# A change to a kernel

A Trainium2 kernel in Tile. Each change is traced through the code before it is run; then its result is given, and at the end why.

## The inputs

From the reference program:

~~~python
D_MODEL = 1024
BATCH = 1
SEQ = 512
DEPTH = 2
DEC_BATCH = 1
DEC_SEQ = 64
PAST_LEN = 1024
CHUNK = 64
EPS = 1e-6
GLA_HEADS = 4
GLA_KEY_DIM = D_MODEL // 2
GLA_VALUE_DIM = D_MODEL
GLA_DK = GLA_KEY_DIM // GLA_HEADS
GLA_DV = GLA_VALUE_DIM // GLA_HEADS
GLA_GATE_RANK = 16
GLA_GATE_NORM = 16.0
SSD_INNER = 2 * D_MODEL
SSD_HEADDIM = 64
SSD_HEADS = SSD_INNER // SSD_HEADDIM
SSD_GROUPS = 4
SSD_DSTATE = 128
CONV_WIDTH = 4
SSD_CONV_DIM = SSD_INNER + 2 * SSD_GROUPS * SSD_DSTATE
N_BRANCH = 2
IN_SPLITS = (GLA_KEY_DIM, GLA_KEY_DIM, GLA_VALUE_DIM, GLA_VALUE_DIM, GLA_GATE_RANK,
             SSD_INNER, SSD_CONV_DIM, SSD_HEADS, N_BRANCH * D_MODEL)
D_IN_PROJ = sum(IN_SPLITS)
PEER_HEADS = 8
PEER_NKEYS = 128
PEER_EXPERTS = PEER_NKEYS * PEER_NKEYS
PEER_DQ = 256
PEER_TOPK = 16
PEER_TOKEN_BLOCK = 128
kernel_name = "hybrid_gla_ssd_peer_streaming_step"
~~~

The reference program's inputs, by name, type and shape:

~~~text
x_prompt: float32 [1, 512, 1024]
x_sample: float32 [1, 64, 1024]
state_gla: float32 [2, 1, 4, 128, 256]
state_ssd: float32 [2, 1, 32, 64, 128]
state_conv: float32 [2, 1, 3, 3072]
c_prompt: float32 [1, 1024]
c_sample: float32 [1, 1024]
w_ada: float32 [2, 1024, 6144]
b_ada: float32 [2, 6144]
norm1_w: float32 [2, 1024]
w_in: float32 [2, 1024, 10288]
gla_gk_w2: float32 [2, 16, 512]
gla_gk_b: float32 [2, 512]
gla_norm_w: float32 [2, 256]
gla_proj: float32 [2, 1024, 1024]
ssd_conv_w: float32 [2, 4, 3072]
ssd_conv_b: float32 [2, 3072]
ssd_dt_bias: float32 [2, 32]
ssd_A_log: float32 [2, 32]
ssd_D: float32 [2, 32]
ssd_norm_w: float32 [2, 2048]
ssd_proj: float32 [2, 2048, 1024]
w_out: float32 [2, 1024, 1024]
norm2_w: float32 [2, 1024]
peer_wq: float32 [2, 1024, 2048]
peer_keys1: float32 [2, 8, 128, 128]
peer_keys2: float32 [2, 8, 128, 128]
peer_u: float32 [2, 16384, 1024]
peer_v: float32 [2, 16384, 1024]
final_norm_w: float32 [1024]
~~~

## The kernel

This version passes the check below. Parts that the changes do not touch are left out, as marked.

~~~python
import math
from contextlib import ExitStack
import concourse.bass as bass
import concourse.tile as tile
from concourse import mybir
from concourse._compat import with_exitstack
F32 = mybir.dt.float32
F32R = mybir.dt.float32r
I32 = mybir.dt.int32
U32 = mybir.dt.uint32
AF = mybir.ActivationFunctionType
ALU = mybir.AluOpType
PSUM = bass.MemoryType.PSUM
DRAM = bass.MemoryType.DRAM
P = 128
L = 2
D = 1024
KB = 8
NS = 64
NP = 512
T = NS + NP
HT = T // 2
EPS = 1e-6
TILES = [(0, NS)] + [(NS + P * i, P) for i in range(NP // P)]
NBLK = 128
EB = 128
GT = 128
TD = T - GT
QTILES = [(TD, GT)] + [(P * i, min(P, TD - P * i)) for i in range((TD + P - 1) // P)]
TG = 64
NG = TD // TG
SB = 2
NB1 = 62
GC = 0.5
G0 = 4
# ... lines 36 to 41 stand in the diff
               ("gnw", 2), ("snw", 16), ("Dc", 16), ("prev", 72), ("fw", 8)):
    SM[_n] = (_off, _off + _w)
    _off += _w
NSM = _off
class Weights:
    def __init__(self, nc, raw, parts, raw_bufs, lead):
        self.nc, self.raw, self.parts = nc, raw, parts
        self.items, self.rt, self.sp = [], {}, {}
        self.nd = self.ns = 0
# ... lines 51 to 67 stand in the diff
    def _split(self, i):
        a, pool, tag = self.items[i]
        pool = pool if pool is self.parts else pool[0]
        w = a.shape[-1]
        r = self.rt.pop(i)
        hi = pool.tile([P, w], F32R, name=f"{tag}hi{i}", tag=tag + "hi")
        lo = pool.tile([P, w], F32R, name=f"{tag}lo{i}", tag=tag + "lo")
        self.nc.scalar.activation(hi, r, AF.Copy)
        self.nc.gpsimd.tensor_tensor(lo, r, hi.bitcast(F32), op=ALU.subtract)
        self.sp[i] = (hi, lo)
    def advance(self, upto):
        while self.ns < min(upto, self.stop, len(self.items)):
            while self.nd <= self.ns:
                self._load(self.nd)
# ... lines 82 to 93 stand in the diff
        for s in st:
            s[2] += s[1]
            while s[3] and s[2] >= 1.0:
                s[2] -= 1.0
                s[3] = next(s[0], None) is not None
    if drain:
        for s in st:
            for _ in s[0]:
                pass
def pace(main, side):
    a = b = 0.0
    for t in main:
        a += t
        while b <= a:
            t = next(side, None)
            if t is None:
                return
            b += t
    for _ in side:
        pass
# ... lines 114 to 117 left out
def hybrid_kernel(ctx, tc, A, O):
    nc = tc.nc
    PE, DV, AC, PO = nc.tensor, nc.vector, nc.scalar, nc.gpsimd
# ... lines 121 to 124 left out
    rawp = pool("rawp", 3)
    wp = pool("wp", 2)
# ... lines 127 to 129 left out
    def ppt(name):
        return pp.tile([P, 2, 512], F32, name=name, tag="pp")
    def pat(name):
        return pa.tile([P, 512], F32, name=name, tag="pa")
    def halves(ap):
        return ap.rearrange("p (a b) -> p a b", a=2)
    iod = cst.tile([P, P], F32, name="iod")
    PO.iota(iod, pattern=[[1, P]], base=0, channel_multiplier=-1, allow_small_or_imprecise_dtypes=True)
    iota = cst.tile([P, P], F32, name="iota")
    PO.iota(iota, pattern=[[1, P]], base=0, channel_multiplier=0, allow_small_or_imprecise_dtypes=True)
# ... lines 140 to 150 left out
    DV.tensor_reduce(sel, ident.rearrange("p (g c) -> p c g", g=4)[:, 0:2, :], axis=mybir.AxisListType.X,
                     op=ALU.add)
    xs_dram = dram.tile([P, KB, T], F32, name="xs_dram")
    g_dram = [dram.tile([NG, P, P, TG], F32, name=f"g_dram{l}") for l in range(L)]
    a_dram = [dram.tile([NB1, P, TD], F32, name=f"a_dram{l}") for l in range(L)]
    W = Weights(nc, rawp, wp, 3, 1)
    def rstd_of(tp, sums, n, eps, name, tags=("rs_v", "rs_r"), bufs=1):
        v = tp.tile([P, T], F32, name=name + "v", tag=tags[0], bufs=bufs)
        for c, ps in sums:
            DV.tensor_scalar(v[:, c], ps, 1.0 / n, eps, op0=ALU.mult, op1=ALU.add)
        r = tp.tile([P, T], F32, name=name + "r", tag=tags[1], bufs=bufs)
# ... lines 162 to 164 left out
        DV.scalar_tensor_tensor(r, v, 1.5, r, op0=ALU.add, op1=ALU.mult)
        return r
    H2 = [slice(0, HT), slice(HT, T)]
    class SumSq:
        def __init__(self, tp, nb, name, tag="sq", bufs=2):
            self.tp, self.nb, self.name, self.tag, self.bufs = tp, nb, name, tag, bufs
            self.ps = [pat(f"{name}{a}") for a in range(2)]
            self.i, self.pend = 0, None
        def square(self, blk):
            sq = self.tp.tile([P, T], F32, name=f"{self.name}q{self.i}", tag=self.tag, bufs=self.bufs)
            AC.activation(sq, blk, AF.Square)
            self.pend = sq
        def more(self, blk):
            sq = self.tp.tile([P, T], F32, name=f"{self.name}m{self.i}", tag=self.tag, bufs=self.bufs)
            AC.activation(sq, blk, AF.Square)
            PO.tensor_add(self.pend, self.pend, sq)
        def mm(self):
            if self.pend is None:
                return
            for a in range(2):
                PE.matmul(self.ps[a][:, :HT], ones, self.pend[:, H2[a]], start=self.i == 0, stop=self.i == self.nb - 1)
            self.i += 1
            self.pend = None
        def sums(self):
# ... lines 189 to 195 stand in the diff
        def scale(k):
            if k < KB:
                t_ = tp.tile([P, T], F32, name=f"{name}t{k}", tag=tags[0], bufs=nb)
                (PO if k % 3 == 1 else DV).tensor_mul(t_, x[:, k, :], r)
                ts[k] = t_
        for k in range(nb - 1):
            scale(k)
        for k in range(KB):
            t_ = ts.pop(k)
            f = (fp or tp).tile([P, T], F32, name=f"{name}f{k}", tag=tags[1], bufs=2)
            for s, c in STR:
                AC.activation(f[:, c], t_[:, c], AF.Identity, scale=sc[:, k, s:s + 1], bias=sh[:, k, s:s + 1])
# ... lines 208 to 216 stand in the diff
        return sm[l][:, a:b]
    def cond_setup():
        c = cst.tile([P, KB, 2], F32, name="adac")
        nc.scalar.dma_start(c, A["cT"].rearrange("p (k s) -> p k s", s=2))
        for l in range(L):
            s_ = cst.tile([P, NSM], F32, name=f"sm{l}")
            nc.scalar.dma_start(s_, A["small"][l])
            sm.append(s_)
            mods.append(cst.tile([P, 48, 2], F32, name=f"mod{l}"))
        th = cst.tile([P, KB, 2], F32, name="adath")
        AC.activation(th, c, AF.Tanh, scale=0.5)
        DV.tensor_scalar(th, th, 0.5, 0.5, op0=ALU.mult, op1=ALU.add)
        cp = cst.tile([P, KB, 32], F32, name="adacp")
        DV.memset(cp, 0.0)
        DV.tensor_mul(cp[:, :, 0:2], th, c)
        silc.append(cp)
        for l in range(L):
            for n in ("convw", "convb", "gnw"):
                DV.tensor_scalar(smc(l, n), smc(l, n), 0.5, None, op0=ALU.mult)
    def ada_gen(tp, l, chunks, bufs):
# ... lines 237 to 239 left out
        def load(i):
            if i < len(todo):
                n, kh = todo[i]
                w = tp.tile([P, 4, 512], F32, name=f"adaw{l}_{n}_{kh}", tag="adaw", bufs=bufs)
                nc.sync.dma_start(w, A["w_ada"][l, n, :, 4 * kh:4 * kh + 4, :])
# ... lines 245 to 248 left out
        for i, (n, kh) in enumerate(todo):
            if kh == 0:
                ps = pat(f"adaps{l}_{n}")
            load(i + bufs - 1)
            w = wt_.pop(i)
            for g in range(4):
                PE.matmul(ps[32 * g:32 * g + 32, :], cp[:, 4 * kh + g, :], w[:, g, :], start=kh == 0,
# ... lines 256 to 259 left out
            r = tp.tile([P, 512], F32, name=f"adar{l}_{n}", tag="adar", bufs=1)
            AC.activation(r, ps, AF.Copy)
            yield 1
            mp = pat(f"adamp{l}_{n}")
            for j in range(4):
                PE.matmul(mp[:, 2 * j:2 * j + 2], r[:, j * P:(j + 1) * P], sel, start=True, stop=True)
            b = slice(4 * n, 4 * n + 4)
            DV.tensor_tensor(m[:, b, :], mp[:, :8].rearrange("p (b s) -> p b s", s=2),
                             smc(l, "b_ada")[:, b].unsqueeze(2).to_broadcast([P, 4, 2]), op=ALU.add)
            for c0, nm in ((2, "n1w"), (8, "n2w")):
                if n in (c0, c0 + 1):
                    o = 4 * (n - c0)
                    DV.scalar_tensor_tensor(m[:, b, :], m[:, b, :], 1.0,
                                            smc(l, nm)[:, o:o + 4].unsqueeze(2).to_broadcast([P, 4, 2]),
                                            op0=ALU.add, op1=ALU.mult)
            if n in (4, 5):
                DV.tensor_scalar(m[:, b, :], m[:, b, :], 0.5, None, op0=ALU.mult)
            yield 1
    def mixer(l, x, r):
# ... lines 279 to 291 stand in the diff
                x = tp.tile([P, KB, T], F32, name=f"x{l}")
                for k in range(KB):
                    nc.sync.dma_start(x[:, k, :], A["xT"][:, k, :])
                ss = SumSq(tp, KB, "x0s")
                for k in range(KB):
                    ss.square(x[:, k, :])
                    ss.mm()
# ... lines 299 to 305 stand in the diff
            xh, xl = src or (hh, hl)
            hi, lo = nxt()
            ps = ppt(f"pj{l}_{cur[0]}")
            for k in range(nk):
                ws = slice(k * mcols, (k + 1) * mcols)
                for j, (w, xx) in enumerate(((hi, xh), (hi, xl), (lo, xh))):
                    for a in range(2):
                        PE.matmul(ps[:mcols, a, :HT], w[:, ws], xx[:, k, H2[a]],
                                  start=k == 0 and j == 0, stop=k == nk - 1 and j == 2)
                if k % 2 == 1 and k < nk - 1:
                    yield 1
            evac(ps)
            yield 1
        mst = ExitStack()
        bg = mst.enter_context(tc.tile_pool(name=f"bg{l}", bufs=1))
        def big(name, slot):
            return bg.tile([P, KB, T], F32, name=f"{name}{l}", tag=f"big{slot}")
        pfp = mst.enter_context(tc.tile_pool(name=f"pf{l}", bufs=2))
        sst = ExitStack()
        sg = sst.enter_context(tc.tile_pool(name=f"sg{l}", bufs=1))
        wk = sst.enter_context(tc.tile_pool(name=f"wk{l}", bufs=2))
        qk = big("qk", 0)
# ... lines 328 to 334 left out
        o_ = slice(32, 64)
        gl = dts[0:16, 1, :]
        xx, de, du, dl = (dts[o_, i, :] for i in range(4))
        dcol = sg.tile([64, 2], F32, name="dcol")
        na = sg.tile([64, 1], F32, name="na")
        gw = sg.tile([16, 512], F32, name="gw", tag="Ss")
        nc.scalar.dma_start(dcol[o_, :], A["dtA"][l])
        nc.scalar.dma_start(gw, A["gkw"][l])
        rst = wk.tile([P, T], F32, name="rst", tag="ext")
        DV.memset(rst, 1.0)
        for c0, n in TILES:
            DV.memset(rst[:, c0:c0 + 1], 0.0)
        att_sb = []
        for i in range(2):
            t_ = sg.tile([P, 4, P], F32, name=f"att{i}")
# ... lines 350 to 357 stand in the diff
            yield 1
            for h in range(4):
                pg = [pat(f"pg{l}_{h}_{a}") for a in range(2)]
                for a in range(2):
                    PE.matmul(pg[a][:, :HT], gw[:, h * P:(h + 1) * P], gl[:, H2[a]], start=True, stop=True)
                    DV.tensor_scalar(u[h][:, H2[a]], pg[a][:, :HT], gkb[:, h:h + 1], -1.0, op0=ALU.add, op1=ALU.mult)
                DV.scalar_tensor_tensor(e[h], u[h], -1.0, u[h], op0=ALU.mult, op1=ALU.max)
                yield 1
            DV.scalar_tensor_tensor(de, xx, -1.0, xx, op0=ALU.mult, op1=ALU.max)
            AC.activation(de, de, AF.Exp, scale=-1.0)
            for h in range(4):
                AC.activation(e[h], e[h], AF.Exp, scale=-1.0)
            AC.activation(na[o_], dcol[o_, 1:2], AF.Exp)
            DV.tensor_scalar(na[o_], na[o_], -1.0, None, op0=ALU.mult)
            DV.tensor_scalar(du, de, 1.0, None, op0=ALU.add)
            yield 1
            AC.activation(dl, du, AF.Ln)
            for h in range(4):
                AC.activation(e[h], e[h], AF.Ln, bias=1.0)
# ... lines 377 to 383 left out
            DV.scalar_tensor_tensor(xx, xx, 0.0, dl, op0=ALU.max, op1=ALU.add)
            DV.tensor_scalar(dl, xx, na[o_], None, op0=ALU.mult)
            yield 1
            for h in range(4):
                DV.scalar_tensor_tensor(u[h], u[h], 0.0, e[h], op0=ALU.max, op1=ALU.add)
                DV.tensor_tensor_scan(bp[:, h, :], rst, u[h], 0.0, op0=ALU.mult, op1=ALU.add)
                yield 1
            for t, (c0, n) in enumerate(TILES):
                pt = pat(f"dtp{l}_{t}")
                PE.transpose(pt[:n, 0:32], xx[:, c0:c0 + n], ident[o_, 32:64])
                PE.transpose(pt[:n, 32:64], dl[:, c0:c0 + n], ident[o_, 32:64])
# ... lines 395 to 397 left out
            for t, (c0, n) in enumerate(TILES):
                pt = pat(f"dtq{l}_{t}")
                PE.matmul(pt[:n, 0:32], ugt[:n, :n], datok[:n, t, :], start=True, stop=True)
                PE.matmul(pt[:, 32:64], ones[:n, :], datok[:n, t, :], start=True, stop=True)
# ... lines 402 to 405 left out
        vt = big("v", 1)[:, 0:8, :].rearrange("p k t -> p (k t)")[:, 0:4 * D].rearrange("p (t c) -> p t c", t=4)
        vs = sg.tile([NS, D], F32, name="vs", tag="Ss")
# ... lines 408 to 410 left out
        def v_evac(ps, b):
            f = pfp.tile([P, T], F32, name=f"vf{b}", tag="pf")
            AC.activation(halves(f), ps[:, :, :HT], AF.Copy)
            pend.append((b, f))
        def v_tr():
            while pend:
                b, f = pend.pop()
                pt, pu = pat(f"vp{l}_{b}"), pat(f"vu{l}_{b}")
                PE.transpose(pu[:NS, :P], f[:, 0:NS], ident)
                for t in range(4):
                    c0 = TILES[t + 1][0]
                    PE.transpose(pt[:, t * P:(t + 1) * P], f[:, c0:c0 + P], ident)
# ... lines 423 to 429 stand in the diff
                for i, _ in enumerate(proj(lambda ps: v_evac(ps, b))):
                    if i == 1:
                        v_tr()
                    yield 1
        cvo = sg.tile([P, 24, 2, 3], F32, name="cvo")
        def conv(ps, cb, dst):
            w, bb, pv = smc(l, "convw"), smc(l, "convb"), smc(l, "prev")
# ... lines 437 to 439 left out
            AC.activation(ext[:, 3:NS + 3], ps[:, 0, 0:NS], AF.Copy)
            AC.activation(ext[:, NS + 6:HT + 6], ps[:, 0, NS:HT], AF.Copy)
            AC.activation(ext[:, HT + 6:T + 6], ps[:, 1, :HT], AF.Copy)
# ... lines 443 to 447 left out
            def tap(i):
                if i == 0:
                    DV.tensor_scalar(c, ext[:, 0:N], w[:, 4 * cb:4 * cb + 1], bb[:, cb:cb + 1],
                                     op0=ALU.mult, op1=ALU.add)
                else:
                    DV.scalar_tensor_tensor(c, ext[:, i:i + N], w[:, 4 * cb + i:4 * cb + i + 1], c,
                                            op0=ALU.mult, op1=ALU.add)
# ... lines 455 to 457 left out
            def fin():
                DV.scalar_tensor_tensor(dst[:, 0:NS], th[:, 0:NS], 1.0, c[:, 0:NS], op0=ALU.add, op1=ALU.mult)
                DV.scalar_tensor_tensor(dst[:, NS:T], th[:, NS + 3:N], 1.0, c[:, NS + 3:N], op0=ALU.add, op1=ALU.mult)
            cq.extend([lambda: (tap(0), tap(1)), lambda: tap(2), act, fin])
        cq = []
        def conv_gen(hf, xs, bc):
            for i in range(12):
                cb = (16 + 2 * hf + i) if i < 2 else (20 + 2 * hf + i - 2) if i < 4 else 8 * hf + i - 4
                dst = bc[:, i, :] if i < 4 else xs[:, i - 4, :]
                it = proj(lambda ps: conv(ps, cb, dst))
                while True:
                    if cq:
                        cq.pop(0)()
                    if next(it, None) is None:
                        break
                    yield 1
            while cq:
                cq.pop(0)()
        def gla_gen():
            S = sg.tile([P, 4, 256], F32, name="Sg")
            nc.scalar.dma_start(S, A["sgla"][l])
            pr = {}
            def prep(t):
                c0, n = TILES[t]
                cs = slice(c0, c0 + n)
# ... lines 483 to 486 left out
                def ex(src, sc, j):
                    e = wk.tile([P, 4, P], F32, name=f"ge{t}_{j}", tag="wt")[:, :, :n]
                    AC.activation(e, src, AF.Exp, scale=sc)
# ... lines 490 to 561 left out
        def ssd_gen(hf, xs, bc):
# ... lines 563 to 599 left out
            for t, (c0, n) in enumerate(TILES):
# ... lines 601 to 625 left out
                def inter(g):
# ... lines 627 to 629 left out
                    pe = pat(f"pe{l}{hf}_{t}_{g}").rearrange("p (b i) -> p b i", b=4)
                    yt = pat(f"yt{l}{hf}_{t}_{g}").rearrange("p (b i) -> p b i", b=4)
                    for b in range(4):
                        PE.matmul(yt[:, b, :n], S[:, 8 * g + 2 * b:8 * g + 2 * b + 2, :].rearrange("p h e -> p (h e)"),
                                  bc[:, 2 + g, cs], start=True, stop=True)
                    for b in range(4):
                        PE.matmul(pe[:, b, :n], ab[:n, 2 * b:2 * b + 2, :].rearrange("p h e -> p (h e)"),
# ... lines 637 to 642 left out
                def y_out(g, yi, yy):
                    if yy is not None:
                        DV.tensor_add(yy[:, :, :n], yy[:, :, :n], yi[:, :, :n])
                        yi = yy
                    for b in range(4):
                        xb = xs[:, 4 * g + b, cs]
                        c = 8 * hf + 4 * g + b
                        DV.scalar_tensor_tensor(xb, xb, Dc[:, c:c + 1], yi[:, b, :n], op0=ALU.mult, op1=ALU.add)
                def state(g):
                    ds = pat(f"sds{l}{hf}_{t}_{g}").rearrange("p (h e) -> p h e", h=8)
                    PE.matmul(ds.rearrange("p h e -> p (h e)"), bt[:n, g, :],
# ... lines 654 to 662 left out
                for g in range(2):
# ... lines 664 to 670 left out
                    yi = pat(f"yi{l}{hf}_{t}_{g}").rearrange("p (b i) -> p b i", b=4)
# ... lines 672 to 678 left out
                    yield 1
                if t == 0 or t == 4:
                    nc.sync.dma_start(O["ssd"][l, 0 if t == 0 else 1, hf], S)
        def gate_evac(ps, y, b):
            th = pfp.tile([P, T], F32, name=f"gth{cur[0]}", tag="pf")
            AC.activation(halves(th), ps[:, :, :HT], AF.Tanh, scale=0.5)
            DV.scalar_tensor_tensor(halves(th), halves(th), 1.0, ps[:, :, :HT], op0=ALU.add, op1=ALU.mult)
            DV.tensor_mul(y[:, b, :], y[:, b, :], th)
# ... lines 687 to 694 stand in the diff
        xs0 = big("xs0_", 2)
        weave(conv_gen(0, xs0, bc0), (gla_gen(), 11 / 46))
        bc1 = sg.tile([P, 4, T], F32, name="bc1", tag="small9_0")
        xs1 = big("xs1_", 1)
        weave(conv_gen(1, xs1, bc1), (ssd_gen(0, xs0, bc0), 31 / 46), (gla_norm(), 12 / 40))
        weave(chain(gate_gen(qk), gate_gen(xs0)), (ssd_gen(1, xs1, bc1), 31 / 62))
        nc.sync.dma_start(O["conv"][l], cvo.rearrange("p a b c -> p (a b c)"))
        sst.close()
        mg = mst.enter_context(tc.tile_pool(name=f"mg{l}", bufs=1))
        def parts(name):
            return (mg.tile([P, KB, T], F32R, name=name + "hi", tag="phi"),
                    mg.tile([P, KB, T], F32R, name=name + "lo", tag="plo"))
        def split(dst, y, b):
            AC.activation(dst[0][:, b, :], y, AF.Copy)
# ... lines 709 to 713 left out
        def norm_gen(xs, hf):
            for g in range(2):
                ss = SumSq(mg, 1, f"sn{l}_{hf}{g}", "ssq")
# ... lines 717 to 719 left out
                r = rstd_of(mg, ss.sums(), 512.0, 4 * EPS, f"sr{hf}{g}")
# ... lines 721 to 726 left out
        oT = parts("oT")
        weave(gate_gen(xs1), (chain(split_gen(oT, qk), norm_gen(xs0, 0)), 22 / 31))
        def sig_gen(src, out):
            for b in range(8):
                th = [None]
                def ev(ps):
                    th[0] = pfp.tile([P, T], F32, name=f"sg{cur[0]}", tag="pf")
                    AC.activation(halves(th[0]), ps[:, :, :HT], AF.Tanh, scale=0.5)
                yield from proj(ev)
                yield from proj(lambda ps: out(b, th[0], ps), src)
        mm = big("m", 0)
        def out_a(b, th, ps):
            DV.scalar_tensor_tensor(halves(mm[:, b, :]), halves(th), 1.0, ps[:, :, :HT], op0=ALU.add, op1=ALU.mult)
        ex = []
        if l == 0:
            ex = [(chain(ada_gen(mg, 0, range(4, 12), 3), ada_gen(mg, 1, range(12), 3)), 82 / 158)]
        side = ex
        weave(sig_gen(oT, out_a), (norm_gen(xs1, 1), 14 / 50), *side, drain=False)
        y0 = parts("y0T")
        for _ in split_gen(y0, xs0):
            pass
        brb = big("brb", 2)
        def sp_gen():
            for b in range(8):
                yield from proj(lambda ps: AC.activation(halves(brb[:, b, :]), ps[:, :, :HT], AF.Copy), y0)
        weave(sp_gen(), *side, drain=False)
        y1 = parts("y1T")
        for _ in split_gen(y1, xs1):
            pass
        x = big("xr", 1)
        nc.sync.dma_start(x, xsrc)
        def out_b(b, th, ps):
            DV.tensor_tensor(halves(brb[:, b, :]), halves(brb[:, b, :]), ps[:, :, :HT], op=ALU.add)
            DV.scalar_tensor_tensor(brb[:, b, :], th, 1.0, brb[:, b, :], op0=ALU.add, op1=ALU.mult)
            DV.tensor_add(mm[:, b, :], mm[:, b, :], brb[:, b, :])
        weave(sig_gen(y1, out_b), *side)
        mT = parts("mT")
        for _ in split_gen(mT, mm):
            pass
        ss = SumSq(mg, KB, f"n2s{l}", "ssq")
        def x_out(ps, b):
            for a, c, s in ((0, slice(0, NS), 0), (0, slice(NS, HT), 1), (1, slice(HT, T), 1)):
                pc = slice(c.start - a * HT, c.stop - a * HT)
                DV.scalar_tensor_tensor(x[:, b, c], ps[:, a, pc], ga1[:, b, s:s + 1], x[:, b, c],
                                        op0=ALU.mult, op1=ALU.add)
            ss.mm()
            ss.square(x[:, b, :])
        for b in range(8):
# ... lines 775 to 780 stand in the diff
            PE.transpose(hps[k // 4][:, (k % 4) * P:(k % 4 + 1) * P], f[:, TD:T], ident)
# ... lines 782 to 791 stand in the diff
        ub, vb = {}, {}
        AH = NB1
        for i in range(AH):
            ub[i] = W.add([A["uT"][l, i]])
        un = AH
        for sb in range(EB // SB):
            for i in range(SB * sb, SB * sb + SB):
                vb[i] = W.add([A["v"][l, i]], vpl, "v")
            if SB * sb >= NB1 - 2 * SB:
                for i in range(un, min(un + SB, EB)):
# ... lines 802 to 807 stand in the diff
        gidx = hp.tile([P, P], I32, name=f"gidx{l}", tag="gidx")
        gw = hp.tile([P, P], F32, name=f"gw{l}", tag="gw")
        agp = [up, 3]
        ag = {}
        def u_gen(b):
            hi, lo = W.get(ub[b])
            ps = pat(f"u{l}_{b}")
            for k in range(KB):
                ws = slice(k * P, (k + 1) * P)
                for j, (w, x) in enumerate(((hi, hh), (hi, hl), (lo, hh))):
                    PE.matmul(ps[:, :TD], w[:, ws], x[:, k, :TD], start=k == 0 and j == 0, stop=k == KB - 1 and j == 2)
                if k % 2 == 1 and k < KB - 1:
# ... lines 820 to 827 left out
        def gather_u():
            for j in range(P):
                g = gp.tile([P, D], F32, name=f"gu{j}", tag="g")
                PO.indirect_dma_start(out=g, out_offset=None, in_=A["u"],
# ... lines 832 to 839 left out
        def dot(j):
            g = gts.pop(j)
            DV.scalar_tensor_tensor(g, g, 1.0, h2t, op0=ALU.mult, op1=ALU.mult, accum_out=act[:, j:j + 1])
        def gather_v():
            AC.activation(act, act, AF.Gelu)
            DV.tensor_mul(gw, gw, act)
            for j in range(P):
                g = gp.tile([P, D], F32, name=f"gv{j}", tag="g")
                PO.indirect_dma_start(out=g, out_offset=None, in_=A["v"].rearrange("l b e d -> (l b e) d"),
# ... lines 849 to 856 left out
            for i in range(2):
                ps = pat(f"gt{l}_{i}")
                for b in range(4):
                    PE.transpose(ps[:, b * P:(b + 1) * P], gacc[:, (4 * i + b) * P:(4 * i + b + 1) * P], ident)
                AC.activation(acc[:, 4 * i:4 * i + 4, TD:T], ps.rearrange("p (b t) -> p b t", b=4), AF.Copy)
            yield 1
        def vadd(j):
            g = gts.pop(j)
            if j == 0:
                DV.tensor_scalar(gacc, g, gw[:, 0:1], None, op0=ALU.mult)
            else:
                DV.scalar_tensor_tensor(gacc, g, gw[:, j:j + 1], gacc, op0=ALU.mult, op1=ALU.add)
        st = ExitStack()
        t1 = st.enter_context(tc.tile_pool(name=f"pk{l}", bufs=1))
        keys = t1.tile([P, 16, P], F32, name="keys")
        nc.scalar.dma_start(keys, A["keys"][l])
        NQ = len(QTILES)
        s = t1.tile([P, NQ, 16, P], F32, name="s")
        v = t1.tile([P, NQ, 16, 16], F32, name="tv")
        ix = t1.tile([P, NQ, 16, 16], U32, name="tix")
        ixf = t1.tile([P, NQ, 8, 2, 16], F32, name="tixf")
        for ti, (c0, n) in enumerate(QTILES):
            if n < P:
                PO.memset(v[n:, ti], 0.0)
                PO.memset(ixf[n:, ti], 0.0)
# ... lines 882 to 888 stand in the diff
                b, qT = sc_q.pop(0)
                for t0 in range(0, NQ, 4):
                    ps = pat(f"sc{l}_{b}_{t0}")
                    for ti in range(t0, min(t0 + 4, NQ)):
                        c0, n = QTILES[ti]
                        PE.matmul(ps[:n, (ti - t0) * P:(ti - t0 + 1) * P], qT[:, c0:c0 + n], keys[:, b, :],
                                  start=True, stop=True)
                    n = min(QTILES[ti][1] for ti in range(t0, min(t0 + 4, NQ)))
                    w = min(4, NQ - t0)
                    AC.activation(s[:n, t0:t0 + w, b, :], ps[:n, :w * P].rearrange("p (t k) -> p t k", t=w), AF.Copy)
                tk_q.append(b)
        def top1():
            while tk_q:
                b = tk_q.pop(0)
                for ti, (c0, n) in enumerate(QTILES):
                    sb_ = s[:n, ti, b, :]
                    for j in range(2):
                        js = slice(8 * j, 8 * j + 8)
                        DV.max(v[:n, ti, b, js], sb_)
                        DV.max_index(ix[:n, ti, b, js], v[:n, ti, b, js], sb_)
# ... lines 909 to 922 stand in the diff
                        top1()
                wq_evac(ps, b)
        wq_gen()
        def top2_gen():
            yield 2.5
            scores()
            yield 2.5
# ... lines 930 to 933 left out
            for ti, (c0, n) in enumerate(QTILES):
# ... lines 935 to 939 left out
            for eng, dst, src in ((DV, cand, vv), (DV, cid, xv)):
                dst = dst.rearrange("p t h c -> p (t h) c")
                o = 0
                for a, w in enumerate(LENS):
                    eng.tensor_tensor(dst[:, :, o:o + w], src[:, :, 0, a:a + 1].to_broadcast([P, R, w]),
                                      src[:, :, 1, 0:w], op=ALU.add)
                    o += w
                eng.tensor_tensor(dst[:, :, o:o + 8], src[:, :, 0, 8:16],
                                  src[:, :, 1, 0:1].to_broadcast([P, R, 8]), op=ALU.add)
            yield 6
            for ti, (c0, n) in enumerate(QTILES):
                sc = t1.tile([P, 8, 16], F32, name=f"tsc{ti}", tag="tsc", bufs=2)
                px = t1.tile([P, 8, 16], U32, name=f"tpx{ti}", tag="tpx")
                pf = t1.tile([P, 8, 16], F32, name=f"tpf{ti}", tag="tpf", bufs=2)
                eid = t1.tile([P, 8, 16], F32, name=f"teid{ti}", tag="teid", bufs=3)
                for h in range(8):
                    cd = cand[:n, ti, h, :]
                    for j in range(2):
                        js = slice(8 * j, 8 * j + 8)
                        DV.max(sc[:n, h, js], cd)
                        DV.max_index(px[:n, h, js], sc[:n, h, js], cd)
                        if j == 0:
                            DV.match_replace(cd, sc[:n, h, js], cd, -3.0e38)
                DV.tensor_copy(pf[:n], px[:n])
                yield 9.0
                eqs = {}
                for h in range(8 + 3):
                    if h < 8:
                        eq = t1.tile([P, 16, NC_], F32, name=f"teq{ti}_{h}", tag="teq", bufs=4)
                        DV.tensor_tensor(eq[:n], pf[:n, h, :].unsqueeze(2).to_broadcast([n, 16, NC_]),
# ... lines 970 to 975 left out
                    if h >= 3:
                        DV.tensor_reduce(eid[:n, h - 3, :], eqs.pop(h - 3)[:n], axis=mybir.AxisListType.X, op=ALU.add)
# ... lines 978 to 980 left out
                DV.tensor_tensor(g, sc[:n], sc[:n, :, 0:1].to_broadcast([n, 8, 16]), op=ALU.subtract)
                if lag:
                    lag.pop(0)()
# ... lines 984 to 991 left out
        def tail(ti, c0, n, g, tr, eid):
# ... lines 993 to 1008 left out
            def tp():
# ... lines 1010 to 1013 left out
            late.append(tp)
        gst = ExitStack()
        gtp = [None]
        def g_gen():
# ... lines 1018 to 1020 left out
            def finish(p):
                stg, q, oa, ob, gi = p
                ps = pat(f"gb{l}_{gi}_{q}").rearrange("p (t i) -> p t i", t=4)
                for j in range(4):
                    PE.matmul(ps[:, j, :], ob[:, j, :], oa[:, j, :], start=True, stop=True)
                AC.activation(stg[:, :, 4 * q:4 * q + 4].rearrange("p i t -> p t i"), ps, AF.Copy)
                if q == TG // 4 - 1:
                    nc.scalar.dma_start(g_dram[l][gi], stg)
            for gi in range(NG):
                stg = gt.tile([P, P, TG], F32, name=f"stg{gi}", tag="stg", bufs=2)
                for q in range(TG // 4):
# ... lines 1032 to 1037 left out
                    elif q % 4 == 2:
                        for j in range(4):
                            AC.activation(oa[:, j, :], iota, AF.Abs, scale=-1.0, bias=sT[:, 0, t0 + j:t0 + j + 1])
                        AC.activation(oa, oa, AF.Relu, scale=-1.0, bias=1.0)
# ... lines 1042 to 1048 left out
                    pend.append((stg, q, oa, ob, gi))
                    if len(pend) > 3:
                        finish(pend.pop(0))
# ... lines 1052 to 1063 left out
        for _ in uit:
            pass
        gst.close()
        pst.close()
        accp = ExitStack()
        acx = accp.enter_context(tc.tile_pool(name=f"acx{l}", bufs=1))
        acc = acx.tile([P, KB, T], F32, name=f"acc{l}")
        dst_ = ExitStack()
        dp = dst_.enter_context(tc.tile_pool(name=f"dp{l}", bufs=1))
        gp = dst_.enter_context(tc.tile_pool(name=f"gp{l}", bufs=5))
        act = dp.tile([P, P], F32, name="act")
# ... lines 1075 to 1081 stand in the diff
        def load_g(sb):
            if sb < NSB:
                t_ = dp.tile([P, NG, SB * TG], F32, name=f"gt{sb}", tag="gt", bufs=3)
                nc.sync.dma_start(
                    t_, g_dram[l].rearrange("g p i t -> p g i t")[:, :, sb * SB:(sb + 1) * SB, :]
                    .rearrange("p g i t -> p g (i t)"))
                gtile[sb] = t_
# ... lines 1089 to 1093 left out
        ws = {}
        wpend = []
        def weights_of(sb):
            if sb >= NSB:
                return
            gs = gtile.pop(sb)
            for i in range(SB):
                b = sb * SB + i
                a = ag.pop(b)
# ... lines 1103 to 1107 left out
                AC.activation(wh, w, AF.Copy)
                wpend.append((b, w, wh, wl))
        def weights_lo():
            while wpend:
                b, w, wh, wl = wpend.pop(0)
                DV.tensor_tensor(wl, w, wh.bitcast(F32), op=ALU.subtract)
                ws[b] = (wh, wl)
        def v_gen():
# ... lines 1116 to 1120 left out
            for sb in range(NSB):
                load_g(sb + 2)
                vs_ = [W.get(vb[sb * SB + i]) for i in range(SB)]
# ... lines 1124 to 1128 left out
                for dq in range(KB // 2):
                    ps = ppt(f"vo{l}_{sb}_{dq}")
                    for a in range(2):
                        ds_ = slice((2 * dq + a) * P, (2 * dq + a + 1) * P)
                        for i in range(SB):
                            vh, vl = vs_[i]
                            wh, wl = ws[sb * SB + i]
                            for j, (vv_, ww) in enumerate(((vh, wh), (vh, wl), (vl, wh))):
                                PE.matmul(ps[:, a, :TD], vv_[:, ds_], ww,
# ... lines 1138 to 1141 left out
                    else:
                        DV.tensor_tensor(d2, d2, ps[:, :, :TD], op=ALU.add)
# ... lines 1144 to 1151 left out
                    if us and dq % 2 == 1:
                        yield from us.pop(0)
                for i in range(SB):
                    ws.pop(sb * SB + i)
        ga2 = m[:, 40:48, :]
        sq_ = []
        def combine(dq):
            if not sq_:
                sq_.append(SumSq(dp, KB, f"xo{l}", "wf"))
            for b in (2 * dq, 2 * dq + 1):
                for s_, c in STR:
                    DV.scalar_tensor_tensor(acc[:, b, c], acc[:, b, c], ga2[:, b, s_:s_ + 1], xb[b][:, c],
                                            op0=ALU.mult, op1=ALU.add)
# ... lines 1165 to 1167 left out
        def load_x(dq):
            for b in (2 * dq, 2 * dq + 1):
                t_ = dp.tile([P, T], F32, name=f"xb{b}", tag="ag", bufs=3 * SB)
                nc.sync.dma_start(t_, xs_dram[:, b, :])
                xb[b] = t_
        nsteps = 4 * NSB + 4 * (EB - AH)
        weave(v_gen(), (chain(gather_u(), gather_v()), 262 / (nsteps - 40)))
        ss = sq_[0]
        if l + 1 < L:
            nc.sync.dma_start(xs_dram, acc)
        r = rstd_of(acx, ss.sums(), D, EPS, f"xr{l}")
        W.widen(None)
        dst_.close()
# ... lines 1181 to 1191 stand in the diff
    ctx_x[0].close()
def _lay(i):
    import numpy as np
    f = lambda a: np.ascontiguousarray(np.asarray(a, dtype=np.float32))
    g = {k: np.asarray(v) for k, v in i.items()}
    def blocks(w):
        n = w.shape[1] // P
        return w.reshape(w.shape[0] // P, P, n, P).transpose(2, 1, 0, 3).reshape(n, P, -1)
    def col(w):
        return w.reshape(-1, P).T
    A = {}
    x = np.concatenate([g["x_sample"][0], g["x_prompt"][0]], 0)
    A["xT"] = x.T.reshape(KB, P, T).transpose(1, 0, 2)
    c = np.concatenate([g["c_sample"], g["c_prompt"]], 0)
    A["cT"] = c.T.reshape(KB, P, 2).transpose(1, 0, 2).reshape(P, KB * 2)
    A["w_ada"] = g["w_ada"].reshape(L, KB, P, 12, 512).transpose(0, 3, 2, 1, 4)
    small, wblk, wgd = [], [], []
    for l in range(L):
        w = g["w_in"][l]
        o = np.cumsum([0, 512, 512, 1024, 1024, 16, 2048, 3072, 32, 2048])
        q, k, v, go, gl, z, xbc, dt, gt = [w[:, o[j]:o[j + 1]] for j in range(9)]
        gd = np.concatenate([gl, np.zeros((D, 16), w.dtype), dt], 1)
        wgd.append(gd.reshape(KB, P, 64).transpose(1, 0, 2).reshape(P, KB * 64))
        bx = blocks(xbc)
        bz, bg, bt = blocks(z), blocks(go), blocks(gt)
        gp, sp0, sp1 = blocks(g["gla_proj"][l]), blocks(g["ssd_proj"][l][:1024]), blocks(g["ssd_proj"][l][1024:])
        h0 = [16, 17, 20, 21] + list(range(8))
        h1 = [18, 19, 22, 23] + list(range(8, 16))
        seq = [blocks(q), blocks(k), blocks(v), bx[h0], bx[h1], bg, bz[:8], bz[8:],
               np.stack([bt[:8], gp], 1).reshape(16, P, -1), sp0,
               np.stack([bt[8:], sp1], 1).reshape(16, P, -1), blocks(g["w_out"][l]), blocks(g["peer_wq"][l])]
        wblk.append(np.concatenate(seq, 0))
# ... lines 1224 to 1226 left out
        small.append(np.concatenate([
# ... lines 1228 to 1230 left out
    A["small"] = np.stack(small)
    A["wblk"] = np.stack(wblk)
    A["wgd"] = np.stack(wgd)
    A["gkw"] = g["gla_gk_w2"]
    A["dtA"] = np.stack([g["ssd_dt_bias"], g["ssd_A_log"]], -1)
    A["sgla"] = g["state_gla"][:, 0].transpose(0, 2, 1, 3).reshape(L, P, 4, 256)
    A["sssd"] = g["state_ssd"][:, 0].transpose(0, 3, 1, 2).reshape(L, P, 2, 16, 64).transpose(0, 2, 1, 3, 4)
    A["keys"] = np.stack([g["peer_keys1"], g["peer_keys2"]], 2).transpose(0, 4, 1, 2, 3).reshape(L, P, 16, P)
    A["uT"] = g["peer_u"].reshape(L, EB, P, KB, P).transpose(0, 1, 4, 3, 2).reshape(L, EB, P, KB * P)
    A["u"] = g["peer_u"].reshape(L * EB * P, D)
    A["v"] = g["peer_v"].reshape(L, EB, P, D)
    return {k: f(v) for k, v in A.items()}
_OUTS = {"y": (P, KB, T), "gla": (L, 2, P, 4, 256), "ssd": (L, 2, 2, P, 16, 64), "conv": (L, P, 144)}
def _unlay(r):
    import numpy as np
    y = np.asarray(r["y"]).transpose(1, 0, 2).reshape(D, T).T
    gla = np.asarray(r["gla"]).transpose(0, 1, 3, 2, 4)
    ssd = np.asarray(r["ssd"]).transpose(0, 1, 2, 4, 5, 3).reshape(L, 2, 32, 64, P)
    cv = np.asarray(r["conv"]).reshape(L, P, 24, 2, 3).transpose(0, 3, 4, 2, 1).reshape(L, 2, 3, 3072)
# ... lines 1250 to 1253 left out
def _build(shapes):
    import concourse.bacc as bacc
    nc = bacc.Bacc("TRN2", target_bir_lowering=False, num_devices=1)
    A = {k: nc.dram_tensor("in_" + k, s, F32, kind="ExternalInput").ap() for k, s in shapes.items()}
# ... lines 1258 to 1261 left out
def kernel(**inputs):
    from concourse.bass_utils import run_bass_kernel_spmd as run
    A = _lay(inputs)
# ... lines 1265 to 1267 left out
~~~

## The check

Each version is built for the chip and then run in the instruction-level simulator with its race detector on. The run must end, and the outputs must be finite and agree with the reference within bounds. A version can fail by a data race, a semaphore race, a deadlock, NaN or inf, wrong values, a read of memory that it has not written, or a refusal by the build. The simulator fills memory that was never written with NaN and refuses most reads of bytes that still belong to an earlier tile. Tile gives a tile its slot at its first write; tiles of one tag take their slots in the order in which the code first writes them, while other ready work may be reordered; a deadlock over slots is found when the kernel is built.

## Change 1, to the kernel above

~~~diff
--- before.py
+++ after.py
@@ -36,6 +36,7 @@
 TL = 3.0
 LENS = [16, 8, 5, 4, 3, 2, 2, 2]
 NC_ = 50
+NF1, NF2 = 4, 3
 SM = {}
 _off = 0
 for _n, _w in (("b_ada", 48), ("n1w", 8), ("n2w", 8), ("convw", 96), ("convb", 24), ("gkb", 4),
@@ -51,17 +52,18 @@
         self.rb, self.lead = raw_bufs, lead
         self.stop = 1 << 30
         self.extra, self.nl = None, -1
+        self.narrow = 1 << 30
     def widen(self, pool):
         self.extra, self.nl = pool, -1
         self.rb = 5 if pool else 3
     def add(self, aps, pool=None, tag="w"):
         for a in aps:
-            self.items.append((a, pool or self.parts, tag))
+            self.items.append((a, self.parts if pool is None else pool, tag))
         return len(self.items) - len(aps)
     def _load(self, i):
         a = self.items[i][0]
         self.nl += 1
-        src = self.raw if self.extra is None or self.nl % 5 < 3 else self.extra
+        src = self.raw if self.extra is None or i >= self.narrow or self.nl % 5 < 3 else self.extra
         r = src.tile([P, a.shape[-1]], F32, name=f"raw{i}", tag="raw")
         self.nc.sync.dma_start(r, a)
         self.rt[i] = r
@@ -82,12 +84,17 @@
                 self.nd += 1
             self._split(self.ns)
             self.ns += 1
-        while self.nd < min(self.ns + self.rb, len(self.items)):
+        while self.nd < min(self.ns + (3 if self.nd >= self.narrow else self.rb), len(self.items)):
             self._load(self.nd)
             self.nd += 1
     def get(self, i):
         self.advance(i + 1 + self.lead)
         return self.sp.pop(i)
+class Slots:
+    def __init__(self, *tiles):
+        self.free = list(tiles)
+    def tile(self, shape, dtype, name=None, tag=None):
+        return self.free.pop(0)[:, :shape[-1]]
 def weave(main, *sides, drain=True):
     st = [[g, r, 0.0, True] for g, r in sides]
     for _ in main:
@@ -189,7 +196,7 @@
             self.mm()
             return [(H2[a], self.ps[a][:, :HT]) for a in range(2)]
     STR = ((0, slice(0, NS)), (1, slice(NS, T)))
-    def modulate(tp, x, r, sc, sh, name, keep=None, fp=None, tags=("nt", "nf"), nb=3):
+    def modulate(tp, x, r, sc, sh, name, keep=None, fp=None, tags=("nt", "nf"), nb=3, each=None):
         hi = hp.tile([P, KB, T], F32R, name=name + "hi", tag="hhi")
         lo = hp.tile([P, KB, T], F32R, name=name + "lo", tag="hlo")
         ts = {}
@@ -208,9 +215,23 @@
             scale(k + nb - 1)
             DV.tensor_copy(hi[:, k, :], f)
             DV.tensor_tensor(lo[:, k, :], f, hi[:, k, :].bitcast(F32), op=ALU.subtract)
+            if each is not None:
+                each(k, hi, lo)
             if keep is not None:
                 keep(k, f)
         return hi, lo
+    def fan(blocks):
+        def each(k, xh, xl):
+            for (hi, lo), mc, ps in blocks:
+                ws = slice(k * mc, (k + 1) * mc)
+                for j, (w, xx) in enumerate(((hi, xh), (hi, xl), (lo, xh))):
+                    for a in range(2):
+                        PE.matmul(ps[a][:mc, :HT], w[:, ws], xx[:, k, H2[a]], start=k == 0 and j == 0,
+                                  stop=k == KB - 1 and j == 2)
+        return each
+    def pair(name):
+        t_ = ppt(name)
+        return [t_[:, a, :] for a in range(2)]
     sm, mods, mps, silc = [], [], [], []
     def smc(l, n):
         a, b = SM[n]
@@ -279,13 +300,14 @@
         m = mods[l]
         sh1, sc1, ga1 = m[:, 0:8, :], m[:, 8:16, :], m[:, 16:24, :]
         W.lead = 1
-        base = W.add([A["wgd"][l]] + [A["wblk"][l, i] for i in range(NBLK)])
+        base = bases[l]
         cur = [base]
         def nxt():
             i = cur[0]
             cur[0] += 1
             return W.get(i)
-        W.advance(base + 1)
+        if l == 0:
+            W.advance(base + 1)
         xsrc = A["xT"] if l == 0 else xs_dram
         with tc.tile_pool(name=f"nm{l}", bufs=1) as tp:
             if x is None:
@@ -299,7 +321,15 @@
                 r = rstd_of(tp, ss.sums(), D, EPS, "x0")
                 for _ in ada_gen(tp, 0, range(4), 4):
                     pass
-            hh, hl = modulate(tp, x, r, sc1, sh1, f"n1_{l}")
+            alts[l][0].append(Slots(*(tp.tile([P, D], F32R, name=f"alt{l}_{i}") for i in range(4))))
+            W.stop = base + NF1
+            pj = []
+            for i in range(NF1):
+                mc = 64 if i == 0 else P
+                ps = pair(f"f{l}_{i}") if i < 2 else [pat(f"f{l}_{i}_{a}") for a in range(2)]
+                pj.append((nxt(), mc, ps))
+            hh, hl = modulate(tp, x, r, sc1, sh1, f"n1_{l}", each=fan(pj))
+            W.stop = 1 << 30
         if l > 0:
             ctx_x[0].close()
         def proj(evac, src=None, nk=KB, mcols=P):
@@ -350,8 +380,9 @@
             PO.memset(t_, 0.0)
             att_sb.append(t_)
         def gd_evac(ps):
-            AC.activation(halves(gl), ps[:16, :, :HT], AF.Copy)
-            AC.activation(halves(xx), ps[o_, :, :HT], AF.Identity, bias=dcol[o_, 0:1])
+            for a in range(2):
+                AC.activation(gl[:, H2[a]], ps[a][:16, :HT], AF.Copy)
+                AC.activation(xx[:, H2[a]], ps[a][o_, :HT], AF.Identity, bias=dcol[o_, 0:1])
         def gd_gen():
             gkb = smc(l, "gkb")
             u, e = [gdt[:, h, :] for h in range(4)], [gdt[:, 4 + h, :] for h in range(4)]
@@ -423,7 +454,7 @@
                 DV.tensor_copy(vt[:, :, b * P:(b + 1) * P], pt.rearrange("p (t c) -> p t c", t=4))
                 DV.tensor_copy(vs[:, b * P:(b + 1) * P], pu[:NS, :P])
         def qkv_gen():
-            for b in range(8):
+            for b in range(NF1 - 1, 8):
                 sc = 128.0 ** -0.5 if b < 4 else 1.0
                 yield from proj(lambda ps: AC.activation(halves(qk[:, b, :]), ps[:, :, :HT], AF.Copy, scale=sc))
             for b in range(8):
@@ -687,8 +718,10 @@
         def gate_gen(y):
             for b in range(8):
                 yield from proj(lambda ps: gate_evac(ps, y, b))
-        for _ in proj(gd_evac, mcols=64):
-            pass
+        gd_evac(pj[0][2])
+        for b in range(NF1 - 1):
+            for a in range(2):
+                AC.activation(qk[:, b, H2[a]], pj[b + 1][2][a][:, :HT], AF.Copy, scale=128.0 ** -0.5)
         weave(qkv_gen(), (gd_gen(), 26 / 60))
         v_tr()
         bc0 = sg.tile([P, 4, T], F32, name="bc0", tag="bc0")
@@ -775,6 +808,7 @@
             for _ in proj(lambda ps: x_out(ps, b), mT):
                 pass
         nc.scalar.dma_start(xs_dram, x)
+        spare = parts("spare")
         h2t = hp.tile([P, D], F32, name=f"h2t{l}", tag="h2t")
         hps = [pat(f"h2p{l}_{i}") for i in range(2)]
         def keep(k, f):
@@ -782,10 +816,18 @@
             if k % 4 == 3:
                 AC.activation(h2t[:, (k // 4) * 512:(k // 4 + 1) * 512], hps[k // 4], AF.Copy)
         r = rstd_of(mg, ss.sums(), D, EPS, f"n2r{l}")
-        h2 = modulate(mg, x, r, m[:, 32:40, :], m[:, 24:32, :], f"n2_{l}", keep, pfp, ("ssq", "pf"), 2)
+        alts[l][1].append(Slots(*(t_.rearrange("p k t -> p (k t)")[:, i * D:(i + 1) * D]
+                               for i in range(NF2 - 2) for t_ in spare)))
+        W.stop = cur[0] + NF2
+        pq = []
+        for i in range(NF2):
+            ps = pair(f"fq{l}_{i}") if i < 2 else [pat(f"fq{l}_{i}_{a}") for a in range(2)]
+            pq.append((nxt(), P, ps))
+        h2 = modulate(mg, x, r, m[:, 32:40, :], m[:, 24:32, :], f"n2_{l}", keep, pfp, ("ssq", "pf"), 2, fan(pq))
+        W.stop = 1 << 30
         mst.close()
-        return h2, h2t, nxt
-    def peer(l, h2, h2t, nxt):
+        return h2, h2t, nxt, [q_[2] for q_ in pq]
+    def peer(l, h2, h2t, nxt, pq):
         hh, hl = h2
         m = mods[l]
         vpl = [None]
@@ -802,6 +844,8 @@
                     ub[i] = W.add([A["uT"][l, i]])
                 un = min(un + SB, EB)
         W.stop = vb[0]
+        if l + 1 < L:
+            add_mixer(l + 1)
         pst = ExitStack()
         up = pst.enter_context(tc.tile_pool(name=f"up{l}", bufs=1))
         sT = up.tile([P, 3, TD], F32, name="sT")
@@ -882,7 +926,8 @@
         sc_q, tk_q = [], []
         def wq_evac(ps, b):
             qT = t1.tile([P, T], F32, name=f"qT{b}", tag="qT", bufs=3)
-            AC.activation(halves(qT), ps[:, :, :HT], AF.Copy)
+            for a in range(2):
+                AC.activation(qT[:, H2[a]], ps[a][:, :HT], AF.Copy)
             sc_q.append((b, qT))
         def scores():
             while sc_q:
@@ -909,14 +954,16 @@
                         if j == 0:
                             DV.match_replace(sb_, v[:n, ti, b, js], sb_, -3.0e38)
         def wq_gen():
-            for b in range(16):
+            for b, ps in enumerate(pq):
+                wq_evac(ps, b)
+            for b in range(NF2, 16):
                 hi, lo = nxt()
-                ps = ppt(f"wq{l}_{b}")
+                ps = pair(f"wq{l}_{b}")
                 for k in range(KB):
                     ws = slice(k * P, (k + 1) * P)
                     for j, (w, x) in enumerate(((hi, hh), (hi, hl), (lo, hh))):
                         for a in range(2):
-                            PE.matmul(ps[:, a, :HT], w[:, ws], x[:, k, H2[a]],
+                            PE.matmul(ps[a][:, :HT], w[:, ws], x[:, k, H2[a]],
                                       start=k == 0 and j == 0, stop=k == KB - 1 and j == 2)
                     if k == 3:
                         scores()
@@ -1075,7 +1122,8 @@
         gacc = dp.tile([P, D], F32, name="gacc")
         agp[:] = [dp, 3 * SB]
         vpl[0] = dst_.enter_context(tc.tile_pool(name=f"vp{l}", bufs=2 * SB))
-        W.stop, W.lead = 1 << 30, 2
+        W.stop, W.lead = (bases[l + 1] + 2 if l + 1 < L else 1 << 30), 2
+        W.narrow = W.stop - 2
         W.widen(dst_.enter_context(tc.tile_pool(name=f"rq{l}", bufs=2)))
         NSB = EB // SB
         gtile = {}
@@ -1181,11 +1229,21 @@
         ctx_x[0] = accp
         return acc, r
     ctx_x = [None]
+    bases, alts = {}, {}
+    def add_mixer(l):
+        first, second = alts[l] = [], []
+        w = [A["wgd"][l]] + [A["wblk"][l, i] for i in range(NBLK)]
+        bases[l] = W.add(w[:2])
+        W.add(w[2:NF1], first)
+        q0 = 1 + NBLK - 16
+        W.add(w[NF1:q0 + 2])
+        W.add(w[q0 + 2:q0 + NF2], second)
+        W.add(w[q0 + NF2:])
+    add_mixer(0)
     cond_setup()
     x = r = None
     for l in range(L):
-        h2, h2t, nxt = mixer(l, x, r)
-        x, r = peer(l, h2, h2t, nxt)
+        x, r = peer(l, *mixer(l, x, r))
     for k in range(KB):
         DV.scalar_tensor_tensor(x[:, k, :], x[:, k, :], smc(0, "fw")[:, k:k + 1], r, op0=ALU.mult, op1=ALU.mult)
         nc.sync.dma_start(O["y"][:, k, :], x[:, k, :])
~~~

### Trace

1. Hunks in order.
- `NF1, NF2 = 4, 3`: constants.
- `Weights`: `narrow`, `pool is None`, a raw source and window rule for `i >= self.narrow`; pool `rawp`, tag `raw`. New class `Slots`.
- `modulate` gains `each`; new `fan` and `pair`, on PSUM tags `pp` and `pa`.
- `mixer`: base from `bases[l]`; four tiles `alt{l}_{i}` in `nm{l}`; four blocks projected inside `modulate`; `gd_evac` per half; `qkv_gen` starts at 3; three explicit q copies.
- End of `mixer`: `spare` on tags `phi`/`plo`, three query blocks fanned, returned as `pq`.
- `peer`: `add_mixer(l + 1)`; `wq_evac` per half; `wq_gen` starts from `pq`; `W.stop` and `W.narrow` for the v phase.
- Tail: `add_mixer`, new call form.

2. Are the items numbered right? `w` has 1 + 128 = 129 entries. `first, second = alts[l] = [], []` binds both targets to the same two lists. Entries: `w[:2]` in parts, `w[2:4]` in `first`, q0 = 113, `w[4:115]` parts, `w[115:116]` `second`, `w[116:]` parts. In `_lay`, 4+4+8+12+12+8+8+8+16+8+16+8 = 112 blocks precede `peer_wq`, so w[113] is the first query block. An empty list is falsy, and `self.parts if pool is None else pool` keeps it. The numbering holds.

3. First fan, l = 0, base 0. `W.advance(1)` splits 0 and loads up to 3. `W.stop` = 4. get(0): upto 2, splits 1. get(1): upto 3, splits 2 into `first[0]`, which was appended just before. get(2): splits 3. get(3): upto 5, held at 4. Slots hands out 2 × (hi, lo) = 4 tiles, exactly four. The two `wp` slots hold items 0 and 1. Do the four `alt` tiles share a slot? They carry distinct names and no tag, like `sm{l}`, `mod{l}` and `att{i}`, all of which are live together in passing code. Item 0 is 512 wide and is read at k*64..k*64+64, last 448..512; the others at 896..1024 for k = 7. All bytes read are written by the split.

4. PSUM in the first fan: i = 0, 1 take two `pp` tiles (four banks), i = 2, 3 take four `pa` tiles. That is all 8 banks. The pool sizes are in omitted lines 127 to 129. With `pp` two-deep, four banks stay for `pa`; the printed lines contradict nothing there but do not prove it. Each half has its own bank, so no `start` clears another open group's bits; the Trainium skill's PSUM page says `first_mm` clears the bits of the whole bank in the quadrants written. The `SumSq` banks of `x0s` (or `xo0`) are read by `rstd_of` and the ada banks by their evacuations, all earlier in code, so their releases do not depend on the fan.

5. Operands of the fan: `hi[:, k, :]` and `lo[:, k, :]` are written by DV before `each(k, hi, lo)`. Outputs are `[:mc, :288]` fp32. At k = 0, j = 0 start; at k = 7, j = 2 stop. These are the same three products as `proj`.

6. Evacuation: `ps[a][:16, :HT]` to `gl[:, H2[a]]`, and partitions 32:64 to `xx`, matching `wgd` columns 0..15 and 32..63. The `dcol` DMA precedes. q blocks 0, 1, 2 come from pj[1..3] with the q scale; `cur` is then base+4, which is wblk[3], and `qkv_gen` starts at b = 3. This agrees. All eight banks are read before any new PSUM tile is asked for in the printed lines.

7. Pacing: `gw` and `vs` share tag `Ss`. Can `vs` now be written before the last read of `gw`? `proj` yields 4 times (k = 1, 3, 5 and the end). `qkv_gen` formerly gave 32 steps before v, now 20. The first nonempty `v_tr` comes in main step 20+4+2 = 26. `gd_gen` reads `gw` last in its fifth `next`; 26/60 reaches 5 at main step 12. 12 is before 26, so that one closes.

8. Same question for `gdt`, whose tile is in omitted lines 328 to 334. Before step 26's code the side has advanced floor(25 × 0.4333) = 10 times; before, floor(37 × 0.4333) = 16. If `gdt` lay on `big1`, as `vt` does, the scans would still need it when `vt` is first written. On `big2`, whose next user `xs0` is written only after the weave drains, nothing changes. The slot is not shown. This stays a residual risk, not a finding.

9. Second fan. At the last `w_out` block get(base+112) advances to base+114, so +113 is split into parts. Stop becomes base+116. get(+113) splits +114 in parts, get(+114) splits +115 into `second[0]`, get(+115) is held. `range(NF2 - 2)` over two spare tiles gives hi and lo, each 1024 of 4608 columns. `spare` waits for `mT` on `phi`/`plo`, whose matmuls are all earlier in code. `mst.close()` comes after the fan, so no later reader of `spare` exists.

10. PSUM there: two `pp`, two `pa` for the third block, then hps[0] and hps[1]: four `pa`. The `n2s` sums were consumed by `rstd_of` first. Transposes go to other banks than the open groups. This needs no more than step 4.

11. Arguments: `keep, pfp, ("ssq", "pf"), 2, fan(pq)` fill keep, fp, tags, nb, each in order. `peer(l, *mixer(...))` passes h2, h2t, nxt, pq.

12. `wq_gen`: three `wq_evac` fill the three `qT` slots. Block 3 calls `scores()` at k = 3, which drains all three, then evacuates into a freed slot. A fourth early block would have blocked; three do not. Key order in `sc_q` remains 0, 1, 2, and b = 3 takes item base+116 = wblk[115]. Correct.

13. v phase of layer 0. Items end ..., ub126, ub127, vb124..vb127, then base. Stop is base+2 and lead 2. get(vb126) splits base, get(vb127) splits base+1, both into `wp`. ub126 and ub127 are ordered before vb124, and the `us` generators are drained inside their step, so their reads precede. Raw: for nd ≥ narrow = base the window is 3 and the source is `rawp`, so at most three unsplit raws stand on its three slots; earlier ones are split. After the last get nd = base+5: raws +2, +3, +4 in `rawp`, none in `rq0`, which closes with `dst_`. `widen(None)` strands nothing.

14. Layer 1: get(base) and get(base+1) find splits; the latter's advance to base+3 splits +2, with `alts[1][0]` already filled. With lead 2 the last get of the v phase splits only up to base+1, so no earlier split reads an empty `pool[0]`. In peer 1's v phase, stop is 1<<30 and `narrow` is above every index; `len` bounds the loads.

15. Space: `nm` grows 16 KiB. nm0 is about 88 KiB with x and `adaw`, beside hhi/hlo 36, raw and parts 28 KiB and small tiles; far from the limit. `mg` does not grow, since `spare` reuses tags.

16. Weighing: no printed line leads to a failure. The riskiest new access is the split of the next layer's weights before `rq` closes, closed by `i >= self.narrow`. Residual doubts are the omitted PSUM depths and `gdt`'s slot under the shifted pacing, either of which would show as a deadlock. The forecast is a pass.

Verdict before the run: it passes the check (chance of passing: 79 in 100).

### Result

The version passed the check.

## Why change 1 passed

A near version deadlocked:

~~~text
DeadlockException: Deadlock detected!
Tile whi2_282 (needed by I-284, InstActivation from kernel.py::77) is waiting for a slot of tag 'whi' of pool 'wp' (bufs=2); all of that tag's slots are held by whi0_120, whi1_275.
Tile raw5_286 (needed by I-287, InstDMACopy from kernel.py::68) is waiting for a slot of tag 'raw' of pool 'rawp' (bufs=3); all of that tag's slots are held by raw2_126, raw3_128, raw4_279.
If the tiles on a line above must be live at the same time, raise bufs= for their tag or give some of them another tag.
  line 1323, in kernel: nc = _build({k: v.shape for k, v in A.items()})
  line 1317, in _build: with tile.TileContext(nc) as tc:
~~~

From that version to this one:

~~~diff
--- before.py
+++ after.py
@@ -59,5 +59,5 @@
     def add(self, aps, pool=None, tag="w"):
         for a in aps:
-            self.items.append((a, pool or self.parts, tag))
+            self.items.append((a, self.parts if pool is None else pool, tag))
         return len(self.items) - len(aps)
     def _load(self, i):
~~~

The change could most easily have broken where four projections run side by side inside `modulate`. `fan` loops over k outermost, so each block's hi and lo weights stay live from k = 0 to k = 7. Pool `wp` has two slots per tag, and the first fan needs four pairs.

The change gives items 2 and 3 to the list `first`, which holds a `Slots` object over four `alt` tiles. When `add_mixer` calls `W.add(w[2:NF1], first)`, that list is still empty. An empty Python list is falsy, so `pool or self.parts` stores `wp` instead. `self.parts if pool is None else pool` keeps the list, and `_split` reads `pool[0]` only after `alts[l][0].append(...)` has filled it.

The near run shows the other case. `whi2_282` waits in `wp` while `whi0_120` and `whi1_275` hold both slots. Those are released only after the matmuls at k = 7, and the fan's matmuls at k = 0 already need block 2. `raw5_286` is the consequence: `raw2_126`, one of the three raws holding the slots, cannot be released before that split. The slot rule comes from the task's account of Tile and from the message; the falsy list comes from the code. The query fan relies on the same line for its third block.

On a chip. No chip run of this version is shown, and a pass in the simulator leaves that open.

The trace in hindsight. The forecast was right. Step 2 decided it: it saw that "An empty list is falsy" and that the new test keeps the list. Step 3 followed the items into the four tiles, and steps 9 and 14 did the same for the query block and layer 1. Steps 4 and 8 rested on left-out lines, the PSUM pool depths and the slot of `gdt`, and said so. The pass settles for this build that the slots suffice and that no deadlock or race comes from the shifted pacing; it does not show where `gdt` lies.

To carry over. When a pool or container is passed before it is filled, check whether the default is chosen by truth value or by `is None`, then count how many tiles of the fallback tag must be live at once.
